# A change to a kernel

A Trainium2 kernel in raw Bass. Each change is traced through the code before it is run; then its result is given, and at the end why.

## The inputs

From the reference program:

~~~python
D_MODEL = 1024
BATCH = 1
SEQ = 512
DEPTH = 2
DEC_BATCH = 1
DEC_SEQ = 64
PAST_LEN = 512
CHUNK = 64
Q_BLOCK = 128
HEAD_DIM = 64
N_HEADS = (3 * D_MODEL // 4) // HEAD_DIM
MIX_WIDTH = N_HEADS * HEAD_DIM
MEM_WIDTH = D_MODEL // 4
N_MEM_HEADS = MEM_WIDTH // HEAD_DIM
N_MEM = 256
D_FF = -(-8 * D_MODEL // (3 * 256)) * 256
N_FOX = (DEPTH + 1) // 2
N_SB = DEPTH // 2
FOX_IN = 3 * MIX_WIDTH + N_HEADS + MEM_WIDTH
SB_IN = 3 * MIX_WIDTH + MEM_WIDTH
EPS = 1e-6
SCALE = HEAD_DIM ** -0.5
kernel_name = "fox_stickbreak_memory_streaming_step"
_drawn_inputs = setup_inputs
def setup_inputs(seed: int = 0) -> dict:
    key = jax.random.key(seed)
    ks = jax.random.split(key, 24)
    nrm = lambda k, shape, s=1.0: jax.random.normal(k, shape, jnp.float32) * s
    return {
        "x_prompt": nrm(ks[0], (BATCH, SEQ, D_MODEL)),
        "x_sample": nrm(ks[1], (DEC_BATCH, DEC_SEQ, D_MODEL)),
        "mem_prompt": nrm(ks[2], (BATCH, N_MEM, D_MODEL)),
        "cache_fox_k": nrm(ks[3], (N_FOX, DEC_BATCH, PAST_LEN, N_HEADS, HEAD_DIM)),
        "cache_fox_v": nrm(ks[4], (N_FOX, DEC_BATCH, PAST_LEN, N_HEADS, HEAD_DIM)),
        "cache_fox_logf": jax.nn.log_sigmoid(2.0 + nrm(ks[5], (N_FOX, DEC_BATCH, PAST_LEN, N_HEADS))),
        "cache_sb_k": nrm(ks[6], (N_SB, DEC_BATCH, PAST_LEN, N_HEADS, HEAD_DIM)),
        "cache_sb_v": nrm(ks[7], (N_SB, DEC_BATCH, PAST_LEN, N_HEADS, HEAD_DIM)),
        "cache_mem_k": nrm(ks[8], (DEPTH, DEC_BATCH, N_MEM, N_MEM_HEADS, HEAD_DIM)),
        "cache_mem_v": nrm(ks[9], (DEPTH, DEC_BATCH, N_MEM, N_MEM_HEADS, HEAD_DIM)),
        "g_mix": 1.0 + nrm(ks[10], (DEPTH, D_MODEL), 0.02),
        "w_in_fox": nrm(ks[11], (N_FOX, D_MODEL, FOX_IN), D_MODEL ** -0.5),
        "b_f": 2.0 + nrm(ks[12], (N_FOX, N_HEADS), 0.5),
        "w_in_sb": nrm(ks[13], (N_SB, D_MODEL, SB_IN), D_MODEL ** -0.5),
        "g_mem": 1.0 + nrm(ks[14], (DEPTH, D_MODEL), 0.02),
        "w_mem_kv": nrm(ks[15], (DEPTH, D_MODEL, 2 * MEM_WIDTH), D_MODEL ** -0.5),
        "w_out": nrm(ks[16], (DEPTH, MIX_WIDTH + MEM_WIDTH, D_MODEL), (MIX_WIDTH + MEM_WIDTH) ** -0.5),
        "g_ffn": 1.0 + nrm(ks[17], (DEPTH, D_MODEL), 0.02),
        "w_gate_up": nrm(ks[18], (DEPTH, D_MODEL, 2 * D_FF), D_MODEL ** -0.5),
        "w_down": nrm(ks[19], (DEPTH, D_FF, D_MODEL), D_FF ** -0.5),
        "g_final": 1.0 + nrm(ks[20], (D_MODEL,), 0.02),
    }
def setup_inputs(seed=0):
    import zlib
    import numpy as np
    out = dict(_drawn_inputs(seed))
    spreads = {}
    factors = {'g_mem': 2.76, 'g_ffn': 2.871, 'g_final': 8.632, 'cache_sb_k': 8.0, 'cache_sb_v': 3.172}
    for name, (base, spread) in spreads.items():
        noise = np.random.default_rng([zlib.crc32(name.encode()), seed]).standard_normal(out[name].shape)
        drawn = base * np.exp(spread * noise) if base else spread * noise
        out[name] = __import__('jax').numpy.asarray(drawn.astype(out[name].dtype))
    for name, factor in factors.items():
        out[name] = (out[name] * factor).astype(out[name].dtype)
    return out
~~~

## The kernel

This version passes the check below. Parts that the changes do not touch are left out, as marked.

~~~python
from contextlib import ExitStack
import concourse.bass as bass
import concourse.mybir as mybir
import numpy as np
from concourse.alu_op_type import AluOpType as ALU
F32 = mybir.dt.float32
F32R = mybir.dt.float32r
BF16 = mybir.dt.bfloat16
ACT = mybir.ActivationFunctionType
AX = mybir.AxisListType.X
P = 128
D_MODEL = 1024
SEQ = 512
DEC = 64
# ... lines 15 to 17 left out
HEADS = 12
# ... lines 19 to 24 left out
TOK = DEC + SEQ
HALF = TOK // 2
KT = D_MODEL // P
FT = D_FF // P
PAIRS = HEADS // 2
MEM_PAIRS = MEM_HEADS // 2
QT = SEQ // P
MB = N_MEM // P
KEYS_S = PAST + DEC
SLAB = KT * P
IN_TILES = 2 + 3 * PAIRS
OUT_TILES = KT
GU_TILES = 2 * FT
CHUNKS = (6, 8, 8)
CHUNK0 = (0, 6, 14)
OUT_PAIRS = KT // 2
PRODUCTS = 7
LAYER_UNITS = FT + len(CHUNKS) * OUT_PAIRS
LAYER_PRODUCTS = LAYER_UNITS * PRODUCTS
RING = 3
QCOLS = 4 * P
MKV_TILES = 4
MKV_SLABS = DEPTH * MKV_TILES
# ... lines 48 to 54 stand in the diff
SPARE = range(2, MKV_SLABS)
X_BESIDE = ((), (), (0, 1), (2,), (3,), (4,), (5,), (6, 7))
def at_least(eng, sem, value):
    if not (isinstance(value, int) and value <= 0):
        eng.wait_ge(sem, value)
def build(nc, x_t, mem_t, w_mkv, w_in, w_f, w_out, w_gu, w_dn, gains, b_f, ck, cv, clf, cmk, cmv,
# ... lines 61 to 67 left out
    gain = sb("gain", [P, 7 * KT])
# ... lines 69 to 77 left out
    eps = sb("eps", [P, 1])
# ... lines 79 to 82 left out
    at = lambda name, shape, dt=F32: sb(name, shape, dt, region)
# ... lines 84 to 100 left out
    o_hi = at("o_hi", [P, KT, TOK], F32R)
    o_lo = at("o_lo", [P, KT, TOK], F32R)
    w1_raw = at("w1_raw", [P, 2, SLAB])
    w1_hi = [at(f"w1_hi{i}", [P, SLAB], F32R) for i in range(2)]
    w1_lo = [at(f"w1_lo{i}", [P, SLAB], F32R) for i in range(2)]
# ... lines 106 to 134 left out
    f_new = sb("f_new", [P, 8, HALF])
# ... lines 136 to 145 left out
    psum = lambda name, shape: ctx.enter_context(nc.psum_tensor(name, shape, F32))
    acc = psum("acc", [P, 2, 2, 512])
    score = psum("score", [P, 2, 512])
    turned = psum("turned", [P, 512])
    out_ps = psum("out_ps", [P, 512])
    sem = lambda name: ctx.enter_context(nc.semaphore(name))
# ... lines 152 to 161 left out
    slab_done = sem("slab_done")
    acc_free = sem("acc_free")
# ... lines 164 to 175 left out
    cache_in = [sem(f"cache_in{i}") for i in range(2)]
    cum_in = [sem(f"cum_in{i}") for i in range(2)]
# ... lines 178 to 183 stand in the diff
    sq_added = sem("sq_added")
    rstd_made = sem("rstd_made")
# ... lines 186 to 200 left out
    gained = sem("gained")
    x7_summed = sem("x7_summed")
    x7_hi_made = sem("x7_hi_made")
    x7_lo_made = sem("x7_lo_made")
    kept = sem("kept")
    gate_summed = sem("gate_summed")
    gated = sem("gated")
    silu_made = sem("silu_made")
    gate_made = [sem(f"gate_made{i}") for i in range(2)]
    up_made = sem("up_made")
    prod_made = [sem(f"prod_made{i}") for i in range(2)]
    f_summed = sem("f_summed")
    tail_summed = sem("tail_summed")
    fhi_made = sem("fhi_made")
    flo_made = sem("flo_made")
# ... lines 216 to 219 left out
    sums_made = sem("sums_made")
    dhi_made = sem("dhi_made")
    plain_lo = sem("plain_lo")
    sum_lo = sem("sum_lo")
    d_done = sem("d_done")
    x_added = sem("x_added")
# ... lines 226 to 230 left out
    def raw(s, par, cols=SLAB):
# ... lines 232 to 240 left out
    def halves(tile):
        return tile.rearrange("p (h c) -> p h c", h=2)
# ... lines 243 to 253 left out
        def __init__(self, layer, half, par, mem=False, tiles=(), spread=(0,) * UNITS, fill=0, last=False, counts=None,
                     offset=0):
# ... lines 256 to 314 left out
        last = Call(layer, ATTNS // 2 - 1, 1, False, [(IN_TILES - 1, "v"), (IN_TILES, "o"), (IN_TILES + 1, "o")],
                    (2, 2, 1, 1, 3, 1, 1, 1, 0) + (1,) * 7, last=True, counts=(5, 7, 7), offset=3)
# ... lines 317 to 324 left out
    class Unit:
        def __init__(self, index):
# ... lines 327 to 341 left out
            self.tail = self.gate and at == count - 1
            self.tile = CHUNK0[self.chunk] + self.odd * self.pairs + self.k
            self.before_chunk = (self.index - at) * PRODUCTS
# ... lines 345 to 358 stand in the diff
    def gate_of(h):
        return ffn_b[:, 1 + h, :]
    def copied(u, s):
# ... lines 362 to 370 stand in the diff
        return summed(u, r)
    def f_base(layer, chunk):
        return sum(3 * n // 2 + 3 for n in CHUNKS) * layer + sum(3 * n // 2 + 3 for n in CHUNKS[:chunk])
    def f_count(u, k, block):
        base = f_base(u.layer, u.chunk) + 3 * k
        if block < 2:
            return base + 1
        if k == u.pairs - 1:
            return base + 2 + TAIL_BLOCKS.index(block)
        return base + (2 if block < 4 else 3)
    def f_done(u):
        return f_base(u.layer, u.chunk) + 3 * u.k
    def f_sums(u):
        return u.layer * sum(3 * n // 2 - 2 for n in CHUNKS) + sum(3 * n // 2 - 2 for n in CHUNKS[:u.chunk]) \
            + 3 * u.k + u.odd
    X7_LOWS = 2 * QT - 1 + len(TAIL_BLOCKS)
# ... lines 387 to 394 left out
        def slab(s, par, src, cols=SLAB):
# ... lines 396 to 436 left out
        for layer in range(DEPTH):
# ... lines 438 to 498 left out
        for i, cols in enumerate((slice(HALF, TOK), slice(0, HALF))):
# ... lines 500 to 507 left out
    def _(pool):
        def low(s, par, cols=SLAB):
# ... lines 510 to 542 left out
        for layer in range(DEPTH):
            s0 = layer_slab(layer)
# ... lines 545 to 552 left out
            def plain(u, r):
                n = u.index * PRODUCTS + r
                pool.wait_ge(dhi_made, n + 1)
                pool.tensor_tensor(d_lo[:, n % RING, 0:u.cols], weight(u, r),
                                   d_hi[:, n % RING, 0:u.cols].bitcast(F32), ALU.subtract).then_inc(plain_lo, 1)
# ... lines 558 to 586 stand in the diff
                    pool.wait_ge(wlo_made, s0 + IN_TILES + 3)
                else:
# ... lines 589 to 613 stand in the diff
    @block.tensor
    def _(pe):
        def passes(s, par, k, hi, lo, out, first, last):
# ... lines 617 to 619 left out
            for n, (w, a) in enumerate(parts):
                for h, (c0, c1) in enumerate(cuts):
                    mm = pe.matmul(out[h][:, 0:c1 - c0], w[:, k * P:(k + 1) * P], a[:, c0:c1],
# ... lines 623 to 626 left out
        def begin(s, t):
            pe.wait_ge(wlo_made, s + 1)
            at_least(pe, acc_free, t - 1)
        def product(s, t, par, out, hi, lo, before=None):
            begin(s, t)
            for k in range(KT):
                if before is not None:
                    before(k)
                mm = passes(s, par, k, hi[:, k, :], lo[:, k, :], out, k == 0, k == KT - 1)
            mm.then_inc(slab_done, 1)
# ... lines 637 to 702 left out
        def turn_blocks(n, tile, blocks, beside=None):
# ... lines 704 to 808 left out
        for layer in range(DEPTH):
# ... lines 810 to 815 left out
            if layer == 0:
                pe.wait_ge(wf_lo_made, 1)
                pe.wait_ge(score_free, LAYER_USE[layer] + 2)
                for h in range(2):
                    for k in range(KT):
                        parts = ((wf_hi, xg_hi), (wf_hi, xg_lo), (wf_lo, xg_hi))
                        for n, (w, a) in enumerate(parts):
                            mm = pe.matmul(score[0:HEADS, h, 0:HALF], w[:, k * HEADS:(k + 1) * HEADS],
                                           a[:, k, h * HALF:(h + 1) * HALF],
                                           start=(k == 0 and n == 0), stop=(k == KT - 1 and n == 2))
                    mm.then_inc(score_ready, 1)
# ... lines 827 to 829 left out
            calls(pe, layer, attention)
            so, to = s0 + IN_TILES, t0 + IN_TILES
# ... lines 832 to 838 stand in the diff
                                 skip_group_check=True)
            def mean_half(u, h):
                use = attn_use(layer, ATTNS) + h
                if h == 0:
                    pe.wait_ge(sq_added, (KT - 1) * (2 * layer + 2))
                pe.wait_ge(score_free, use)
                pe.matmul(score[:, 1 - u.index % 2, 0:HALF], mean, sumsq[:, h * HALF:(h + 1) * HALF],
                          start=True, stop=True).then_inc(score_ready, 1)
            pe.wait_ge(score_free, attn_use(layer, ATTNS))
            for prev, u, nxt in layer_units(layer):
                before_prev = units[u.index - 2] if u.at > 1 else None
                for r in range(PRODUCTS):
                    n, bank, f = u.index * PRODUCTS + r, u.bank(r), F_OF[r]
# ... lines 852 to 858 stand in the diff
                        else:
                            pe.wait_ge(x_added, (before_prev.d + 1) * PRODUCTS)
                    elif r == 0 and prev is not None:
                        pe.wait_ge(score_free, attn_use(layer, ATTNS) + 2)
                    elif r == 1 and prev is None:
                        pe.wait_ge(acc_free, to + OUT_TILES)
# ... lines 865 to 881 stand in the diff
                    for k in range(u.kts):
                        if u.gate and prev is None:
                            pe.wait_ge(x7_lo_made, x7_count(layer, k, f))
                        if not u.gate and u.m == 0 and k in (0, u.kts - 1):
                            pe.wait_ge(flo_made, f_count(u, k if k else u.kts - 2, f))
                        hi, lo = (w[:, n % RING, k * P:(k + 1) * P] for w in (d_hi, d_lo))
                        a_hi, a_lo = (x7_hi, x7_lo) if u.gate else (f_hi, f_lo)
                        for i, (w, a) in enumerate(((hi, a_hi), (hi, a_lo), (lo, a_hi))):
# ... lines 890 to 897 stand in the diff
        mean_of(0, sumsq[:, :], True, False)
        mean_of(0, work_c[:, 0, :], False, False)
# ... lines 900 to 902 left out
    def _(act):
        def high(s, par, cols=SLAB):
# ... lines 905 to 910 left out
        def factor(use, width=TOK):
# ... lines 912 to 916 left out
        def split_x(norm, m, g):
            if norm:
                last = units[norm // 2 * LAYER_UNITS - OUT_PAIRS + m // 2].d
                act.wait_ge(x_added, last * PRODUCTS + 6 + m % 2)
            if g is not None:
                act.activation(xg_hi[:, m, :], x[:, m, :], ACT.Copy,
                               scale=gain[:, g * KT + m:g * KT + m + 1]).then_inc(xhi_made, 1)
            square(norm, m, m)
        def square(norm, t, m):
            if t > 2:
                act.wait_ge(sq_added, (KT - 1) * norm + t - 2)
            out = sumsq[:, :] if t == 0 else work_c[:, t % 2, :]
            act.activation(out, x[:, m, :], ACT.Square).then_inc(sq_made, 1)
# ... lines 930 to 1055 left out
        for layer in range(DEPTH):
            s0 = layer_slab(layer)
# ... lines 1058 to 1073 left out
            def d_high(u, r):
                n = u.index * PRODUCTS + r
# ... lines 1076 to 1082 stand in the diff
                else:
                    act.wait_ge(sums_made, sum_count(u, r))
                act.activation(d_hi[:, n % RING, 0:u.cols], weight(u, r), ACT.Copy).then_inc(dhi_made, 1)
# ... lines 1086 to 1119 stand in the diff
                if sums:
                    act.wait_ge(f_summed, f_sums(u) + sums)
                if u.k == 0 and not u.odd:
# ... lines 1123 to 1133 stand in the diff
                for m, h, added in blocks:
                    cols = slice(h * HALF, (h + 1) * HALF)
                    act.wait_ge(x_added, base + added)
                    act.wait_ge(sq_added, (KT - 1) * 2 * DEPTH + m - 2)
                    act.activation(work_c[:, m % 2, cols], x[:, m, cols], ACT.Square).then_inc(sq_made, 1)
            def rstd_half(h):
                out = rstd[:, h * HALF:(h + 1) * HALF]
                act.wait_ge(score_ready, attn_use(layer, ATTNS) + h + 1)
                act.activation(out, score[:, 1 - units[layer * LAYER_UNITS].index % 2, 0:HALF], ACT.Ln, bias=eps[:, :]) \
                    .then_inc(score_free, 1)
                act.drain()
# ... lines 1145 to 1213 stand in the diff
                    high(layer_slab(layer + 1) + t, t)
                if down and u.m == 0:
                    act.preload_act_table_set("natural_log_exp_and_others")
                if u.gate:
                    silu(u, 1)
            if layer < DEPTH - 1:
# ... lines 1220 to 1226 stand in the diff
            act.activation(out, (turned if h else score[:, 0, :])[:, 0:HALF], ACT.Ln, bias=eps[:, :])
            act.drain()
            act.activation(out, out, ACT.Exp, scale=-0.5).then_inc(rstd_made, 1)
    @block.vector
    def _(dve):
        def x_low(norm, m, g):
            dve.wait_ge(xhi_made, KT * (norm // 2) + m + 1)
            dve.scalar_tensor_tensor(out=xg_lo[:, m, :], in0=x[:, m, :],
                                     scalar=gain[:, g * KT + m:g * KT + m + 1],
                                     in1=xg_hi[:, m, :].bitcast(F32), op0=ALU.mult,
                                     op1=ALU.subtract).then_inc(xlo_made, 1)
# ... lines 1238 to 1284 left out
        def queries(slab, tpar, par, scale, stick=False):
# ... lines 1286 to 1387 left out
        for layer in range(DEPTH):
# ... lines 1389 to 1410 left out
            queries(s0 + 1, 1, 1, -SCALE).then_inc(qkv_ready, 1)
            dve.drain()
            dve.sem_inc(acc_free, 1)
            calls(dve, layer, attention)
# ... lines 1415 to 1449 stand in the diff
                elif s == 1:
                    dve.wait_ge(sums_made, u.index * 4 + 1)
                    dve.tensor_tensor(copied(u, 2), copied(u, 1), a11, ALU.subtract).then_inc(sums_made, 1)
                elif s == 2:
                    dve.tensor_tensor(copied(u, 3), a11, a21, ALU.subtract).then_inc(sums_made, 1)
                else:
                    dve.wait_ge(a12_in, 16 * (u.index + 1))
                    dve.wait_ge(sums_made, u.index * 4 + 3)
                    dve.tensor_tensor(copied(u, 0), a12, copied(u, 2), ALU.subtract).then_inc(sums_made, 1)
            def copy_room(u):
                return d_raw[:, 0, 0:u.cols], copied(u, 0), d_raw[:, 2, 0:u.cols], d_raw[:, 3 + u.index % 2, 0:u.cols]
            def d_low(u, r):
                n = u.index * PRODUCTS + r
                dve.wait_ge(dhi_made, n + 1)
                dve.tensor_tensor(d_lo[:, n % RING, 0:u.cols], weight(u, r),
                                  d_hi[:, n % RING, 0:u.cols].bitcast(F32), ALU.subtract).then_inc(sum_lo, 1)
# ... lines 1466 to 1493 stand in the diff
                dve.wait_ge(gate_made[h], u.g + 1)
                if h:
                    dve.wait_ge(up_made, u.g + 1)
                else:
# ... lines 1498 to 1586 stand in the diff
            for k in range(KT):
                dve.scalar_tensor_tensor(out=x[:, k, cols], in0=x[:, k, cols],
                                         scalar=gain[:, 6 * KT + k:6 * KT + k + 1], in1=rstd[:, cols],
# ... lines 1590 to 1592 left out
    rows, cols = w.shape
# ... lines 1594 to 1676 left out
~~~

## The check

Each version is built for the chip and then run in the instruction-level simulator with its race detector on. The run must end, and the outputs must be finite and agree with the reference within bounds. A version can fail by a data race, a semaphore race, a deadlock, NaN or inf, wrong values, a read of memory that it has not written, or a refusal by the build. The simulator fills memory that was never written with NaN and refuses most reads of bytes that still belong to an earlier tile.

## Change 1, to the kernel above

~~~diff
--- before.py
+++ after.py
@@ -48,7 +48,7 @@
 LAYER_TILES = IN_TILES + OUT_TILES
 LAYER_SLABS = IN_TILES + OUT_TILES
 OUT_ORDER = (0, 4, 1, 5, 2, 6, 3, 7)
-TAIL_BLOCKS = (2, 4, 5, 3, 6)
+TAIL_BLOCKS = (4, 2, 5, 3, 6)
 ATTNS = MEM_PAIRS + PAIRS
 UNITS = 2 * QT + 1
 C_ID, C_MEAN, C_FOX, C_FOXS, C_SBN, C_SBNS, C_END = 0, 128, 256, 384, 448, 576, 640
@@ -178,6 +178,7 @@
     kv_stored = sem("kv_stored")
     mem_stored = sem("mem_stored")
     x_new = sem("x_new")
+    out_half = sem("out_half")
     xhi_made = sem("xhi_made")
     xlo_made = sem("xlo_made")
     sq_made = sem("sq_made")
@@ -345,14 +346,14 @@
         def bank(self, r):
             if r % 2 == 0:
                 return score[:, self.index % 2, 0:HALF]
-            return turned[:, 0:HALF] if r == 1 else out_ps[:, 0:HALF]
+            return (turned if (r == 3) == (self.index % 2 == 0) else out_ps)[:, 0:HALF]
     units = [Unit(index) for index in range(DEPTH * LAYER_UNITS)]
     def layer_units(layer):
         mine = units[layer * LAYER_UNITS:(layer + 1) * LAYER_UNITS]
         return zip([None] + mine[:-1], mine, mine[1:] + [None])
-    PLAIN = (0, 1, 6)
-    F_OF = (0, 2, 4, 1, 5, 3, 6)
-    ADD_TO = ((0, 0), (0, 0), (0, 1), (1, 1), (1, 1), (0, 1), (1, 0))
+    PLAIN = (0, 3, 6)
+    F_OF = (0, 1, 4, 2, 5, 3, 6)
+    ADD_TO = ((0, 0), (1, 1), (0, 1), (0, 0), (1, 1), (0, 1), (1, 0))
     ffn_a, ffn_b = (t[:, :, :].rearrange("p a (h c) -> p (a h) c", h=2) for t in (work_a, work_b))
     def kept_of(n):
         return ffn_a[:, n, :] if n < 4 else ffn_b[:, 0, :]
@@ -362,9 +363,9 @@
         n = (u.index + s) % 4
         return acc[:, n // 2, n % 2, 0:u.cols]
     def summed(u, r):
-        return copied(u, {2: 2, 3: 1, 4: 3, 5: 0}[r])
+        return copied(u, {1: 1, 2: 2, 4: 3, 5: 0}[r])
     def sum_count(u, r):
-        return u.index * 4 + {2: 2, 3: 1, 4: 3, 5: 4}[r]
+        return u.index * 4 + {1: 2, 2: 2, 4: 3, 5: 4}[r]
     def weight(u, r):
         if r in PLAIN:
             return d_raw[:, (0, 2, 3 + u.index % 2)[PLAIN.index(r)], 0:u.cols]
@@ -558,29 +559,32 @@
             def f_low(u, own, src):
                 pool.tensor_tensor(f_lo[:, own, u.k, :], src, f_hi[:, own, u.k, :].bitcast(F32), ALU.subtract) \
                     .then_inc(flo_made, 1)
-            def f_blocks(u):
+            def f_sum(u):
                 pool.wait_ge(prod_made[0], u.g + 1)
                 pool.wait_ge(prod_made[1], u.g + 1)
-                made = f_base(u.layer, u.chunk) + 3 * u.k
-                sums = f_sums(u)
-                if not u.odd:
+                if u.odd:
+                    pool.tensor_tensor(f_new[:, 5:7, :], f_new[:, 4:5, :].to_broadcast([P, 2, HALF]),
+                                       f_new[:, 1:3, :], ALU.subtract).then_inc(f_summed, 1)
+                else:
                     pool.tensor_tensor(f_new[:, 1, :], f_new[:, 2, :], f_new[:, 0, :], ALU.subtract) \
                         .then_inc(f_summed, 1)
-                    pool.wait_ge(fhi_made, made + 1)
+            def f_last_sum(u):
+                pool.wait_ge(f_summed, f_sums(u) + 1)
+                pool.tensor_tensor(f_new[:, 7, :], f_new[:, 3, :], f_new[:, 5, :], ALU.subtract).then_inc(f_summed, 1)
+            def f_first_low(u):
+                made = f_base(u.layer, u.chunk) + 3 * u.k
+                pool.wait_ge(fhi_made, made + u.odd + 1)
+                if u.odd:
+                    f_low(u, slice(2, 4), f_new[:, 3:5, :])
+                else:
                     f_low(u, slice(0, 2), f_new[:, 0:2, :])
-                    return
-                pool.tensor_tensor(f_new[:, 5:7, :], f_new[:, 4:5, :].to_broadcast([P, 2, HALF]), f_new[:, 1:3, :],
-                                   ALU.subtract).then_inc(f_summed, 1)
-                pool.wait_ge(f_summed, sums + 1)
-                pool.tensor_tensor(f_new[:, 7, :], f_new[:, 3, :], f_new[:, 5, :], ALU.subtract).then_inc(f_summed, 1)
-                pool.wait_ge(fhi_made, made + 2)
-                f_low(u, slice(2, 4), f_new[:, 3:5, :])
-                pool.wait_ge(fhi_made, made + 3)
+            def f_last_low(u):
+                pool.wait_ge(fhi_made, f_base(u.layer, u.chunk) + 3 * u.k + 3)
                 f_low(u, slice(4, 7), f_new[:, 5:8, :])
-            def f_tail(u):
+            def f_tail(u, blocks):
                 made = f_base(u.layer, u.chunk) + 3 * u.k + 2
-                for n, own in enumerate(TAIL_BLOCKS):
-                    pool.wait_ge(fhi_made, made + n)
+                for own in blocks:
+                    pool.wait_ge(fhi_made, made + TAIL_BLOCKS.index(own))
                     f_low(u, own, f_new[:, own + 1, :])
             for t in range(OUT_TILES):
                 if t == 2:
@@ -589,25 +593,33 @@
                     low(s0 + IN_TILES + t, t % 2)
                 if t:
                     add_square(2 * layer + 1, t - 1)
-            for r in (0, 1):
-                plain(units[layer * LAYER_UNITS], r)
+            plain(units[layer * LAYER_UNITS], 0)
             add_square(2 * layer + 1, KT - 1)
             for prev, u, nxt in layer_units(layer):
                 last = u.chunk == len(CHUNKS) - 1 and not u.gate
+                gated_before = prev is not None and prev.gate and not prev.tail
                 if prev is not None and prev.tail:
-                    f_tail(prev)
-                elif prev is not None and prev.gate:
-                    f_blocks(prev)
+                    f_tail(prev, (4, 2))
+                elif gated_before:
+                    f_sum(prev)
+                plain(u, 3)
+                if prev is not None and prev.tail:
+                    f_tail(prev, (5, 3, 6))
+                elif gated_before:
+                    if prev.odd:
+                        f_last_sum(prev)
+                    f_first_low(prev)
                 if last and u.m:
                     for n in range(2 * u.m - 2, 2 * u.m):
                         add_square(2 * layer + 2, n)
                 plain(u, 6)
+                if nxt is not None:
+                    plain(nxt, 0)
+                if gated_before and prev.odd:
+                    f_last_low(prev)
                 if last and layer < DEPTH - 1 and u.m >= OUT_PAIRS - 2:
                     t = u.m - OUT_PAIRS + 2
                     low(layer_slab(layer + 1) + t, t)
-                if nxt is not None:
-                    plain(nxt, 0)
-                    plain(nxt, 1)
             if layer < DEPTH - 1:
                 for n in range(KT - 2, KT):
                     add_square(2 * layer + 2, n)
@@ -832,7 +844,13 @@
             for t in range(2, OUT_TILES - 1):
                 product(so + t, to + t, t % 2, banks(t % 2), o_hi, o_lo)
             pe.wait_ge(turned_free, 2 * DEPTH + (layer + 1) * LAYER_ROUNDS)
-            product(so + OUT_TILES - 1, to + OUT_TILES - 1, 1, (turned, out_ps), o_hi, o_lo)
+            begin(so + OUT_TILES - 1, to + OUT_TILES - 1)
+            for h, bank in ((1, out_ps), (0, turned)):
+                for k in range(KT):
+                    for n, (w, a) in enumerate(((w1_hi, o_hi), (w1_hi, o_lo), (w1_lo, o_hi))):
+                        mm = pe.matmul(bank[:, 0:HALF], w[1][:, k * P:(k + 1) * P], a[:, k, h * HALF:(h + 1) * HALF],
+                                       start=(k == 0 and n == 0), stop=(k == KT - 1 and n == 2))
+                mm.then_inc(out_half if h else slab_done, 1)
             def mean_of(h, squares, first, last):
                 bank = turned if h else score[:, 0, :]
                 return pe.matmul(bank[:, 0:HALF], mean, squares[:, h * HALF:(h + 1) * HALF], start=first, stop=last,
@@ -852,7 +870,7 @@
                     if r in PLAIN:
                         pe.wait_ge(plain_lo, u.index * 3 + PLAIN.index(r) + 1)
                     else:
-                        pe.wait_ge(sum_lo, u.index * 4 + r - 1)
+                        pe.wait_ge(sum_lo, u.index * 4 + (r if r < 3 else r - 1))
                     if r == 0 and before_prev is not None:
                         if before_prev.gate:
                             pe.wait_ge(prod_made[0], before_prev.g + 1)
@@ -865,17 +883,17 @@
                     elif r == 1 and prev.gate:
                         pe.wait_ge(gate_made[0], prev.g + 1)
                     elif r == 1:
-                        pe.wait_ge(x_added, prev.d * PRODUCTS + 2)
+                        pe.wait_ge(x_added, prev.d * PRODUCTS + 4)
                     elif r == 3 and prev is not None and prev.gate:
                         pe.wait_ge(prod_made[1], prev.g + 1)
                     elif r == 3 and prev is not None:
                         pe.wait_ge(x_added, prev.d * PRODUCTS + 6)
                     if r in (2, 4, 5, 6) and not u.gate:
-                        pe.wait_ge(x_added, u.d * PRODUCTS + r - 1)
+                        pe.wait_ge(x_added, u.d * PRODUCTS + {2: 1, 4: 3, 5: 2, 6: 5}[r])
                     elif r == 6:
                         pe.wait_ge(up_made, u.g + 1)
                     elif r in (2, 4, 5):
-                        pe.wait_ge(kept, u.g * 3 + {2: 1, 4: 2, 5: 3}[r])
+                        pe.wait_ge(kept, u.g * 3 + {2: 1, 4: 3, 5: 2}[r])
                     if r == 6 and u.index == DEPTH * LAYER_UNITS - 1:
                         pe.wait_ge(sq_added, (KT - 1) * 2 * DEPTH + KT - 3)
                         mean_of(1, sumsq[:, :], True, False)
@@ -890,8 +908,8 @@
                             mm = pe.matmul(bank, w, a[:, f, k, :], start=(k == 0 and i == 0 and r in (0, 1, 3)),
                                            stop=(k == u.kts - 1 and i == 2), skip_group_check=True)
                     mm.then_inc(d_done, 1)
-                    if prev is None and r in (2, 4):
-                        mean_half(u, r // 4)
+                    if prev is None and r in (2, 3):
+                        mean_half(u, r - 2)
         pe.wait_ge(sq_made, KT * 2 * DEPTH + KT + 1)
         mean_of(1, work_c[:, 0, :], False, False)
         mean_of(1, work_c[:, 1, :], False, True).then_inc(score_ready, 1)
@@ -1076,7 +1094,7 @@
                 at_least(act, d_done, n - RING + 1)
                 if r == 0:
                     act.wait_ge(a1_in, 16 * (u.index + 1))
-                elif r == 1:
+                elif r == 3:
                     act.wait_ge(a12_in, 16 * (u.index + 1))
                 elif r == 6:
                     act.wait_ge(a22_in[u.index % 2], 16 * (u.index // 2 + 1))
@@ -1086,34 +1104,42 @@
             def copy_a21(u):
                 act.wait_ge(a1_in, 16 * (u.index + 1))
                 if u.at:
-                    act.wait_ge(sum_lo, (u.index - 1) * 4 + 2)
+                    act.wait_ge(sum_lo, (u.index - 1) * 4 + 1)
                 else:
-                    act.wait_ge(x_new, KT * layer + KT - 1)
+                    act.wait_ge(x_new, (KT + 1) * layer + KT - 1)
                 act.activation(copied(u, 0), d_raw[:, 1, 0:u.cols], ACT.Copy).then_inc(a21_copied, 1)
             def gain_x(t):
                 m, odd = OUT_ORDER[t], t % 2
-                act.wait_ge(x_new, KT * layer + t + 1)
+                act.wait_ge(x_new, (KT + 1) * layer + t + 1)
                 at_least(act, x7_lo_made, layer * X7_LOWS + t - odd)
                 out = f_new[:, 3:5, :] if odd else f_new[:, 0:3:2, :]
                 g = (4 + layer) * KT + m
                 act.activation(out, halves(x[:, m, :]), ACT.Copy, scale=gain[:, g:g + 1]).then_inc(gained, 1)
+            def gain_half(h):
+                m = OUT_ORDER[KT - 1]
+                act.wait_ge(x_new, (KT + 1) * layer + KT + 1 - h)
+                if h:
+                    act.wait_ge(x7_lo_made, layer * X7_LOWS + KT - 2)
+                g = (4 + layer) * KT + m
+                act.activation(f_new[:, 3 + h, :], x[:, m, h * HALF:(h + 1) * HALF], ACT.Copy,
+                               scale=gain[:, g:g + 1]).then_inc(gained, 1)
             def x7_high(t):
                 k, odd = divmod(t, 2)
                 own, src = (slice(2, 7), f_new[:, 3:8, :]) if odd else (slice(0, 2), f_new[:, 0:2, :])
-                act.wait_ge(x7_summed, layer * (KT + 1) + t + 1)
+                act.wait_ge(x7_summed, layer * (KT + 2) + t + 1)
                 act.activation(x7_hi[:, own, k, :], src, ACT.Copy).then_inc(x7_hi_made, 1)
             def x7_tail(own):
-                if own < 4:
-                    act.wait_ge(gained, KT * (layer + 1))
+                if own in (2, 3):
+                    act.wait_ge(gained, (KT + 1) * layer + KT + (own == 2))
                 else:
-                    act.wait_ge(x7_summed, layer * (KT + 1) + KT + own // 6)
+                    act.wait_ge(x7_summed, layer * (KT + 2) + KT + {4: 0, 5: 1, 6: 2}[own])
                 act.activation(x7_hi[:, own, QT - 1, :], f_new[:, own + 1, :], ACT.Copy).then_inc(x7_hi_made, 1)
             def keep(u, n):
-                act.wait_ge(d_done, u.index * PRODUCTS + (1, 3, 4)[n])
-                act.activation(kept_of(n), u.bank((0, 2, 3)[n]), ACT.Copy).then_inc(kept, 1)
+                act.wait_ge(d_done, u.index * PRODUCTS + n + 1)
+                act.activation(kept_of(n), u.bank(n), ACT.Copy).then_inc(kept, 1)
             def silu(u, h):
                 act.wait_ge(gated, u.g * 2 + h + 1)
-                act.activation(u.bank(5 if h else 1), gate_of(h), ACT.Silu).then_inc(silu_made, 1)
+                act.activation(u.bank(5 if h else 3), gate_of(h), ACT.Silu).then_inc(silu_made, 1)
             def f_high(u, own, src, sums):
                 act.wait_ge(prod_made[0], u.g + 1)
                 act.wait_ge(prod_made[1], u.g + 1)
@@ -1123,11 +1149,12 @@
                     at_least(act, d_done, u.before_chunk)
                 act.activation(f_hi[:, own, u.k, :], src, ACT.Copy).then_inc(fhi_made, 1)
             def f_tail(u, own):
-                act.wait_ge(prod_made[0], u.g + 1)
-                if own > 2:
+                if own == 2:
+                    act.wait_ge(prod_made[0], u.g + 1)
+                elif own == 3:
                     act.wait_ge(prod_made[1], u.g + 1)
-                if own > 3:
-                    act.wait_ge(tail_summed, u.layer * 2 * len(CHUNKS) + u.chunk * 2 + (2 if own == 6 else 1))
+                else:
+                    act.wait_ge(tail_summed, (u.layer * len(CHUNKS) + u.chunk) * 3 + own - 3)
                 act.activation(f_hi[:, own, u.k, :], f_new[:, own + 1, :], ACT.Copy).then_inc(fhi_made, 1)
             def last_squares(blocks):
                 base = units[-1].d * PRODUCTS
@@ -1145,69 +1172,67 @@
                 act.activation(out, out, ACT.Exp, scale=-0.5).then_inc(rstd_made, 1)
             act.wait_ge(kv_stored, 32 * PAIRS * (layer + 1))
             first = units[layer * LAYER_UNITS]
-            for t in range(OUT_TILES):
+            for t in range(OUT_TILES - 1):
                 if t < OUT_TILES - 2:
                     high(s0 + IN_TILES + t + 2, t % 2)
                 gain_x(t)
-                if t < OUT_TILES - 1:
-                    square(2 * layer + 1, t, OUT_ORDER[t])
-                    x7_high(t)
-                if t == OUT_TILES - 2:
-                    copy_a21(first)
-                    d_high(first, 0)
-                    d_high(first, 1)
-                    d_high(first, 2)
+                square(2 * layer + 1, t, OUT_ORDER[t])
+                x7_high(t)
+            copy_a21(first)
+            d_high(first, 0)
+            d_high(first, 1)
+            gain_half(1)
+            x7_tail(4)
+            d_high(first, 2)
+            gain_half(0)
             x7_tail(2)
-            x7_tail(4)
             square(2 * layer + 1, KT - 1, OUT_ORDER[KT - 1])
             for own in (5, 3, 6):
                 x7_tail(own)
             for prev, u, nxt in layer_units(layer):
                 down = u.chunk == len(CHUNKS) - 1 and not u.gate
+                tail = prev is not None and prev.tail
+                gated_before = prev is not None and prev.gate and not prev.tail
                 if prev is not None:
                     d_high(u, 2)
-                if prev is not None and prev.tail:
+                if tail:
+                    f_tail(prev, 4)
                     f_tail(prev, 2)
-                    f_tail(prev, 4)
                 if u.gate:
                     keep(u, 0)
                 d_high(u, 3)
-                if prev is not None and prev.tail:
+                if tail:
                     f_tail(prev, 5)
-                elif prev is not None and prev.gate:
-                    if prev.odd:
-                        f_high(prev, slice(2, 4), f_new[:, 3:5, :], 0)
-                    else:
-                        f_high(prev, slice(0, 2), f_new[:, 0:2, :], 1)
+                elif gated_before and prev.odd:
+                    f_high(prev, slice(2, 4), f_new[:, 3:5, :], 0)
+                elif gated_before:
+                    f_high(prev, slice(0, 2), f_new[:, 0:2, :], 1)
+                if u.gate:
+                    keep(u, 1)
+                d_high(u, 4)
+                if tail:
+                    f_tail(prev, 3)
+                    f_tail(prev, 6)
+                if nxt is not None:
+                    copy_a21(nxt)
+                if down and u.m:
+                    split_x(2 * layer + 2, 2 * u.m - 2, 1 if layer == 0 else None)
+                if u.gate:
+                    keep(u, 2)
+                d_high(u, 5)
                 if prev is None:
                     rstd_half(0)
-                d_high(u, 4)
-                if prev is not None and prev.tail:
-                    f_tail(prev, 3)
-                    f_tail(prev, 6)
-                elif prev is not None and prev.gate and prev.odd:
+                if gated_before and prev.odd:
                     f_high(prev, slice(4, 7), f_new[:, 5:8, :], 2)
-                if u.gate and prev is not None:
-                    silu(u, 0)
-                if u.gate:
-                    keep(u, 1)
-                d_high(u, 5)
-                if nxt is not None:
-                    copy_a21(nxt)
-                if u.gate:
-                    keep(u, 2)
+                if down and u.m:
+                    split_x(2 * layer + 2, 2 * u.m - 1, 1 if layer == 0 else None)
+                d_high(u, 6)
                 if prev is None:
                     rstd_half(1)
-                d_high(u, 6)
-                if prev is None:
+                if u.gate:
                     silu(u, 0)
-                if down and u.m:
-                    split_x(2 * layer + 2, 2 * u.m - 2, 1 if layer == 0 else None)
                 if nxt is not None:
                     d_high(nxt, 0)
-                if down and u.m:
-                    split_x(2 * layer + 2, 2 * u.m - 1, 1 if layer == 0 else None)
-                if nxt is not None:
                     d_high(nxt, 1)
                 if down and layer < DEPTH - 1 and u.m >= OUT_PAIRS - 2:
                     t = u.m - OUT_PAIRS + 2
@@ -1220,7 +1245,7 @@
                 for m in range(KT - 2, KT):
                     split_x(2 * layer + 2, m, 1)
             else:
-                last_squares(((KT - 2, 0, 2), (KT - 1, 1, 5), (KT - 2, 1, 6), (KT - 1, 0, 7)))
+                last_squares(((KT - 2, 0, 4), (KT - 1, 1, 5), (KT - 2, 1, 6), (KT - 1, 0, 7)))
         for i, h in enumerate((1, 0)):
             out = rstd[:, h * HALF:(h + 1) * HALF]
             act.wait_ge(score_ready, LAYER_USE[DEPTH] + i + 1)
@@ -1415,35 +1440,49 @@
             def residual(t):
                 m = OUT_ORDER[t]
                 dve.wait_ge(slab_done, s0 + IN_TILES + t + 1)
-                if t < OUT_TILES - 1:
-                    dve.tensor_tensor(halves(x[:, m, :]), acc[:, t % 2, :, 0:HALF], halves(x[:, m, :]),
-                                      ALU.add).then_inc(x_new, 1)
-                else:
-                    for bank, cols in ((turned, slice(0, HALF)), (out_ps, slice(HALF, TOK))):
-                        last = dve.tensor_tensor(x[:, m, cols], bank[:, 0:HALF], x[:, m, cols], ALU.add)
-                    last.then_inc(x_new, 1)
+                dve.tensor_tensor(halves(x[:, m, :]), acc[:, t % 2, :, 0:HALF], halves(x[:, m, :]),
+                                  ALU.add).then_inc(x_new, 1)
                 dve.drain()
                 dve.sem_inc(acc_free, 1)
+            def residual_half(h):
+                out = x[:, OUT_ORDER[KT - 1], h * HALF:(h + 1) * HALF]
+                if h:
+                    dve.wait_ge(out_half, layer + 1)
+                else:
+                    dve.wait_ge(slab_done, s0 + IN_TILES + OUT_TILES)
+                dve.tensor_tensor(out, (out_ps if h else turned)[:, 0:HALF], out, ALU.add).then_inc(x_new, 1)
             def x7_sum(t):
-                dve.wait_ge(gained, KT * layer + t + 1)
+                dve.wait_ge(gained, (KT + 1) * layer + t + 1)
                 if t % 2 == 0:
                     dve.tensor_tensor(f_new[:, 1, :], f_new[:, 2, :], f_new[:, 0, :], ALU.subtract) \
                         .then_inc(x7_summed, 1)
                     return
-                second = dve.tensor_tensor(f_new[:, 5:7, :], f_new[:, 4:5, :].to_broadcast([P, 2, HALF]),
-                                           f_new[:, 1:3, :], ALU.subtract)
-                if t == OUT_TILES - 1:
-                    second.then_inc(x7_summed, 1)
-                    return
+                dve.tensor_tensor(f_new[:, 5:7, :], f_new[:, 4:5, :].to_broadcast([P, 2, HALF]),
+                                  f_new[:, 1:3, :], ALU.subtract)
                 dve.drain()
                 dve.tensor_tensor(f_new[:, 7, :], f_new[:, 3, :], f_new[:, 5, :], ALU.subtract).then_inc(x7_summed, 1)
+            def x7_tail_sum(own):
+                one, two = {4: (4, 1), 5: (4, 2), 6: (3, 5)}[own]
+                if own == 4:
+                    dve.wait_ge(gained, (KT + 1) * layer + KT)
+                elif own == 6:
+                    dve.wait_ge(gained, (KT + 1) * layer + KT + 1)
+                    dve.wait_ge(x7_summed, layer * (KT + 2) + KT)
+                dve.tensor_tensor(f_new[:, own + 1, :], f_new[:, one, :], f_new[:, two, :], ALU.subtract) \
+                    .then_inc(x7_summed, 1)
+            def x7_tail_low(own):
+                dve.wait_ge(x7_hi_made, layer * X7_LOWS + KT + TAIL_BLOCKS.index(own))
+                x7_low(KT - 1, own, f_new[:, own + 1, :])
             def x7_low(t, own, src):
                 k = t // 2
                 dve.tensor_tensor(x7_lo[:, own, k, :], src, x7_hi[:, own, k, :].bitcast(F32),
                                   ALU.subtract).then_inc(x7_lo_made, 1)
             def d_sum(u, s):
                 a11, a21, a12, a22 = copy_room(u)
+                if s < 3 and u.at:
+                    dve.wait_ge(sum_lo, u.index * 4 - 2 + s)
                 if s == 0:
+                    at_least(dve, sums_made, u.index * 4)
                     dve.wait_ge(a21_copied, u.index + 1)
                     dve.wait_ge(a22_in[u.index % 2], 16 * (u.index // 2 + 1))
                     dve.tensor_tensor(copied(u, 1), a21, a22, ALU.add).then_inc(sums_made, 1)
@@ -1466,28 +1505,28 @@
             def d_add(u, r):
                 a, h = ADD_TO[r]
                 out = x[:, 2 * u.m + a, h * HALF:(h + 1) * HALF]
-                if r in (1, 4, 5):
-                    dve.wait_ge(x_added, u.d * PRODUCTS + {1: 1, 4: 4, 5: 3}[r])
+                if r in (3, 4, 5):
+                    dve.wait_ge(x_added, u.d * PRODUCTS + r - 2)
                 dve.wait_ge(d_done, u.index * PRODUCTS + r + 1)
                 dve.tensor_tensor(out, u.bank(r), out, ALU.add).then_inc(x_added, 1)
             def gate(u, h):
-                bank = u.bank(5 if h else 1)
-                dve.wait_ge(kept, u.g * 3 + (2 if h else 1))
-                dve.wait_ge(d_done, u.index * PRODUCTS + (6 if h else 2))
-                dve.tensor_tensor(bank, bank, kept_of(1 if h else 0), ALU.add).then_inc(gate_summed, 1)
+                bank = u.bank(5 if h else 3)
+                dve.wait_ge(kept, u.g * 3 + (3 if h else 1))
+                dve.wait_ge(d_done, u.index * PRODUCTS + (6 if h else 4))
+                dve.tensor_tensor(bank, bank, kept_of(2 if h else 0), ALU.add).then_inc(gate_summed, 1)
                 if u.at == 0:
                     dve.wait_ge(rstd_made, 3 * layer + 3 + h)
                 dve.wait_ge(gate_summed, u.g * 2 + h + 1)
                 dve.tensor_tensor(gate_of(h), bank, rstd[:, h * HALF:(h + 1) * HALF], ALU.mult).then_inc(gated, 1)
             def scale_gate(u, h):
-                bank = u.bank(5 if h else 1)
+                bank = u.bank(5 if h else 3)
                 dve.wait_ge(silu_made, u.g * 2 + h + 1)
                 dve.tensor_tensor(bank if h else kept_of(4), bank, rstd[:, h * HALF:(h + 1) * HALF],
                                   ALU.mult).then_inc(gate_made[h], 1)
             def up(u):
-                dve.wait_ge(kept, u.g * 3 + 3)
+                dve.wait_ge(kept, u.g * 3 + 2)
                 dve.wait_ge(d_done, u.index * PRODUCTS + 5)
-                dve.tensor_tensor(kept_of(3), u.bank(4), kept_of(2), ALU.add).then_inc(up_made, 1)
+                dve.tensor_tensor(kept_of(3), u.bank(4), kept_of(1), ALU.add).then_inc(up_made, 1)
             def prod(u, h):
                 slot = (3, 4)[h] if u.odd else (0, 2)[h]
                 at_least(dve, flo_made, f_done(u))
@@ -1498,89 +1537,96 @@
                     dve.wait_ge(d_done, u.index * PRODUCTS + 7)
                 bank, own = (u.bank(5), kept_of(3)) if h else (u.bank(6), kept_of(4))
                 dve.tensor_tensor(f_new[:, slot, :], bank, own, ALU.mult).then_inc(prod_made[h], 1)
-            def tail_sums(u):
-                dve.wait_ge(prod_made[1], u.g + 1)
-                dve.wait_ge(flo_made, f_count(u, u.k, 0))
-                dve.tensor_tensor(f_new[:, 5:7, :], f_new[:, 4:5, :].to_broadcast([P, 2, HALF]), f_new[:, 1:3, :],
-                                  ALU.subtract).then_inc(tail_summed, 1)
-                dve.wait_ge(prod_made[0], u.g + 1)
-                dve.wait_ge(tail_summed, u.layer * 2 * len(CHUNKS) + u.chunk * 2 + 1)
-                dve.tensor_tensor(f_new[:, 7, :], f_new[:, 3, :], f_new[:, 5, :], ALU.subtract).then_inc(tail_summed, 1)
+            def tail_sum(u, own):
+                one, two = {4: (4, 1), 5: (4, 2), 6: (3, 5)}[own]
+                made = (u.layer * len(CHUNKS) + u.chunk) * 3
+                if own == 4:
+                    dve.wait_ge(prod_made[1], u.g + 1)
+                    dve.wait_ge(flo_made, f_count(u, u.k, 0))
+                elif own == 6:
+                    dve.wait_ge(prod_made[0], u.g + 1)
+                    dve.wait_ge(tail_summed, made + 1)
+                dve.tensor_tensor(f_new[:, own + 1, :], f_new[:, one, :], f_new[:, two, :], ALU.subtract) \
+                    .then_inc(tail_summed, 1)
             dve.wait_ge(kv_stored, 32 * PAIRS * (layer + 1))
             first = units[layer * LAYER_UNITS]
-            for t in range(OUT_TILES):
+            for t in range(OUT_TILES - 1):
                 residual(t)
                 if t == 0:
                     low(s0 + IN_TILES + 2)
                 x7_sum(t)
-                if t < OUT_TILES - 1:
-                    own, src = (slice(2, 7), f_new[:, 3:8, :]) if t % 2 else (slice(0, 2), f_new[:, 0:2, :])
-                    dve.wait_ge(x7_hi_made, layer * X7_LOWS + t + 1)
-                    x7_low(t, own, src)
-                if t == OUT_TILES - 2:
-                    for s in range(3):
-                        d_sum(first, s)
-                    d_low(first, 2)
-            for n, own in enumerate(TAIL_BLOCKS):
-                dve.wait_ge(x7_hi_made, layer * X7_LOWS + KT + n)
-                x7_low(KT - 1, own, f_new[:, own + 1, :])
-                if n == 1:
-                    dve.wait_ge(x7_summed, layer * (KT + 1) + KT)
-                    dve.tensor_tensor(f_new[:, 7, :], f_new[:, 3, :], f_new[:, 5, :], ALU.subtract) \
-                        .then_inc(x7_summed, 1)
+                own, src = (slice(2, 7), f_new[:, 3:8, :]) if t % 2 else (slice(0, 2), f_new[:, 0:2, :])
+                dve.wait_ge(x7_hi_made, layer * X7_LOWS + t + 1)
+                x7_low(t, own, src)
+            for n in range(3):
+                d_sum(first, n)
+            d_low(first, 1)
+            residual_half(1)
+            x7_tail_sum(4)
+            x7_tail_low(4)
+            d_low(first, 2)
+            residual_half(0)
+            dve.drain()
+            dve.sem_inc(acc_free, 1)
+            x7_tail_low(2)
+            x7_tail_sum(5)
+            x7_tail_sum(6)
             for prev, u, nxt in layer_units(layer):
                 down = u.chunk == len(CHUNKS) - 1 and not u.gate and layer < DEPTH - 1
                 if prev is not None:
-                    if not prev.gate:
+                    if prev.gate:
+                        prod(prev, 0)
+                    else:
                         d_add(prev, 6)
-                    elif not prev.tail:
-                        prod(prev, 0)
                     d_low(u, 2)
+                    if prev.tail:
+                        tail_sum(prev, 5)
+                        tail_sum(prev, 6)
+                else:
+                    x7_tail_low(5)
+                    x7_tail_low(3)
                 if not u.gate:
                     d_add(u, 0)
                 d_sum(u, 3)
-                d_low(u, 3)
-                if u.gate and prev is not None:
-                    gate(u, 0)
-                elif not u.gate:
+                if prev is None:
+                    x7_tail_low(6)
+                if not u.gate:
                     d_add(u, 1)
                 d_low(u, 4)
-                if u.gate and prev is not None:
-                    scale_gate(u, 0)
-                elif not u.gate:
+                if nxt is not None:
+                    d_sum(nxt, 0)
+                if not u.gate:
                     d_add(u, 2)
                 d_low(u, 5)
-                if u.gate and prev is None:
+                if nxt is not None:
+                    d_sum(nxt, 1)
+                if u.gate:
                     gate(u, 0)
-                if not u.gate:
+                else:
                     d_add(u, 3)
                 if nxt is not None:
-                    d_sum(nxt, 0)
-                    d_sum(nxt, 1)
+                    d_sum(nxt, 2)
                 if u.gate:
                     up(u)
+                    scale_gate(u, 0)
                 else:
                     d_add(u, 4)
                 if down and u.m:
-                    x_low(2 * layer + 2, 2 * u.m - 2, 1)
-                    x_low(2 * layer + 2, 2 * u.m - 1, 1)
+                    x_low(2 * layer + 2, u.m - 1, 1)
+                if u.gate:
+                    gate(u, 1)
+                else:
+                    d_add(u, 5)
                 if nxt is not None:
-                    d_sum(nxt, 2)
-                if not u.gate:
-                    d_add(u, 5)
-                    continue
-                if prev is None:
-                    scale_gate(u, 0)
-                gate(u, 1)
-                scale_gate(u, 1)
+                    d_low(nxt, 1)
+                if u.gate:
+                    scale_gate(u, 1)
+                    prod(u, 1)
                 if u.tail:
-                    prod(u, 0)
-                prod(u, 1)
-                if u.tail:
-                    tail_sums(u)
+                    tail_sum(u, 4)
             d_add(units[(layer + 1) * LAYER_UNITS - 1], 6)
             if layer < DEPTH - 1:
-                for n in range(KT - 2, KT):
+                for n in range(OUT_PAIRS - 1, KT):
                     x_low(2 * layer + 2, n, 1)
         for i, cols in enumerate((slice(HALF, TOK), slice(0, HALF))):
             dve.wait_ge(rstd_made, 3 * DEPTH + 2 + i)
~~~

### Trace

1. Hunks in order.
- `TAIL_BLOCKS` becomes (4,2,5,3,6).
- New semaphore `out_half`.
- `bank(r)`: odd products alternate between `turned` and `out_ps` by unit parity.
- `PLAIN`, `F_OF`, `ADD_TO`, `summed`, `sum_count`: products 1 and 3 trade places.
- Pool: `f_blocks` is split into sum and low parts, and `plain(nxt, 1)` becomes `plain(u, 3)`.
- PE: the last output tile is done by halves; waits on `sum_lo`, `x_added`, `kept` are renumbered; `mean_half` runs after r=2 and r=3.
- ACT: `gain_half`, `keep`, `silu`, `f_tail` and the queue order; `x_new`, `gained` and `x7_summed` get new totals; `last_squares` gets new counts.
- DVE: `residual_half`, `x7_tail_sum`, `x7_tail_low`, waits in `d_sum`, `d_add`, `gate`, `up`, `tail_sum`, and the unit loop order.

2. Arithmetic of the swap. The old pairs were r1: f2, (0,0) and r3: f1, (1,1). The new ones are r1: f1, (1,1), sum copy 1, and r3: f2, (0,0), plain a12. Product 5 still accumulates on product 1's new bank (start only for r in 0,1,3). Even index: r1 and r5 in `out_ps`, r3 in `turned`. Odd index: r1 and r5 in `turned`, r3 in `out_ps`. The algebra is preserved.

3. Do the reads of a bank end before its next write? For down units PE waits `{2: 1, 4: 3, 5: 2, 6: 5}[r]`: r2 after add 0, r4 after add 2, r5 after add 1, r6 after add 4, each the last reader of that bank. Next unit's r1 lands in the previous unit's r3 bank and waits `prev.d * PRODUCTS + 4` or `gate_made[0]`; its r3 lands in the previous r5 bank and waits +6 or `prod_made[1]`. These match for products. `d_add` waits r-2: r3 on add 0, r4 on add 1, r5 on add 2, the same x cells.

4. Gate units. `keep(u, n)` reads banks 0, 1, 2 at `d_done` +1, +2, +3. PE r2 waits kept 1, r5 kept 2, r4 kept 3. `gate(u,0)` adds bank 3 and kept 0; `gate(u,1)` bank 5 and kept 2; `up` bank 4 and kept 1. Before overwrites, kept 1 is protected by PE r6's `up_made`, and kept 0 and 2 by `silu(prev, 1)` preceding on ACT. No hole.

5. Weight sums. `sum_lo` order is r=1,2,4,5, giving 1..4, and PE's `(r if r < 3 else r - 1)` gives 1,2,3,4. `d_sum(u, s)` waits `u.index * 4 - 2 + s`: s=0 reuses `copied(prev, 2)`, whose read by `d_low(prev, 2)` ends at 4i-2 and whose later read by `d_sum(prev, 3)` is covered by the new wait for `sums_made` at `u.index * 4`; s=1's slot is freed at 4i-1; s=2's at 4i. `copy_a21` reuses `copied(prev, 1)`, freed at 4(i-1)+1. The `d_raw` refill waits stand in left-out lines, so they are not judged.

6. Last output tile. h=1 goes to `out_ps` with `out_half`, h=0 to `turned` with `slab_done`. `residual_half(1)` gives `x_new` 9l+8, half 0 gives 9l+9. `gain_half` waits KT+1-h = 8 and 9. `gained` totals 9 per layer, `x7_summed` 7+3=10; tails 4,5,6 wait +8,+9,+10. `f_new[4]` is overwritten only after six lows, which include t=5. First unit indices 0 and 34 are even, so r1 uses `out_ps` and r3 `turned`; r1's `acc_free` wait at `to + OUT_TILES` follows both residual halves. `x7_count` is left out.

7. Could the first unit deadlock? PE runs r2, then `mean_half(u, 0)`, r3, then `mean_half(u, 1)`, which needs `rstd_half(0)`. ACT reaches that after `d_high(u, 5)`, needing `d_done` +3, already given by r2, and sum 4, issued early by DVE. `rstd_half(1)` follows `d_high(u, 6)`, needing +4, given by r3. DVE's `gate(u, 0)` waits for the first half. No cycle appears.

8. Feed-forward tail. `tail_summed` counts three per chunk; ACT waits own-3 = 1,2,3. Pool's and ACT's order 4,2,5,3,6 matches `TAIL_BLOCKS.index`. `f_last_low(prev)` now follows `plain(nxt, 0)`. ACT issues `f_high(prev, slice(4, 7), ...)` before `d_high(nxt, 0)`, and `prod(u, 1)` needs `silu(u, 1)`, later still. No cycle.

9. Final squares. (6,0) is cell (0,0), last added by r3, +4; (7,1) is r4, +5; (6,1) is r5, +6; (7,0) is r6, +7. All agree with the new `ADD_TO`.

10. Other users of the swapped banks: does `mean_of` still find `turned` idle? At `r == 6 and u.index == DEPTH * LAYER_UNITS - 1`, PE waits `sq_added` and issues `mean_of(1, sumsq[:, :], True, False)`. Inside, `bank = turned if h else score[:, 0, :]`, so this writes `turned[:, 0:HALF]` with start set. FT is the sum of `CHUNKS`, 22; `LAYER_UNITS` is 22+3*4=34; the last index is 67, odd. For r=5, `(r == 3) == (self.index % 2 == 0)` is False == False, true, so bank(5) is `turned`. Before the change it was `out_ps`.

11. What orders DVE's read of product 5 before that write? `d_add(u, 5)` waits `d_done` 67*7+6, reads `turned`, and makes `x_added` u.d*7+6. PE at r=6 waited only `u.d * PRODUCTS + 5`, which covers adds 0 to 4. `sq_added` at 28+5 covers squares through m=5, from the previous down unit, so it does not involve this add. `plain_lo` needs `d_high(u, 6)`, whose ring wait is on an earlier `d_done`. Nothing orders the pair: PE may issue the mean matmul straight after product 5 while DVE is starting or streaming its read. The Trainium skill's PSUM page says that a TensorE write and a VectorE read on one bank and quadrant at once is a collision, and start replaces the data. So product 5's contribution may also be lost.

12. Weighing. Steps 2 to 9 close on the printed lines. Step 11 is an unordered write and read of `turned` near the kernel's end, present on every schedule as a missing edge, though value damage depends on timing. The race detector should report it before an output comparison could. The expected result is a data race between PE's `mean_of(1, ...)` in the last unit and DVE's `d_add(u, 5)`.

Verdict before the run: it fails with a data race (chance of passing: 5 in 100).

### Result

The version failed with a data race.

~~~text
PsumBankConflict: PSUM bank conflict (core 0): DVE READ(turned) and the earlier PE WRITE(turned) both use PSUM bank 6, partitions 0-31, and nothing orders them: the earlier instruction is PE instruction #9355 and engine DVE is only synchronized with PE instructions through #9354.
Prior Instruction I-12992 :  PE Matmult wait:S[sq_added]>=33 out=[dt.float32@turned_set:[[512, 128], [1, 288]]] in=[dt.float32@sumsq_set+288:[[576, 128], [1, 288]], dt.float32@cst_set+128:[[640, 128], [1, 128]]] start_tensor_calc=True stop_tensor_calc=False tile_size=(128, 128) tile_position=(0, 0) 
Current Instruction I-21757 : DVE TensorTensor wait:S[d_done]>=475 out=[dt.float32@x_set+3744:[[4608, 128], [1, 288]]] in=[dt.float32@turned_set:[[512, 128], [1, 288]], dt.float32@x_set+3744:[[4608, 128], [1, 288]]] op=AluOpType.add  update:S[x_added]++1
~~~

## Trying a fix

Step 11 found this fault. The earlier PE WRITE(turned), #9355 waiting on sq_added>=33, is mean_of(1, ...); the DVE read waiting on d_done>=475 is d_add(u, 5). PE lacks a wait for that add's x_added count, 23 * 7 + 6 = 167.

~~~diff
--- before.py
+++ after.py
@@ -896,4 +896,5 @@
                         pe.wait_ge(kept, u.g * 3 + {2: 1, 4: 3, 5: 2}[r])
                     if r == 6 and u.index == DEPTH * LAYER_UNITS - 1:
+                        pe.wait_ge(x_added, u.d * PRODUCTS + 6)
                         pe.wait_ge(sq_added, (KT - 1) * 2 * DEPTH + KT - 3)
                         mean_of(1, sumsq[:, :], True, False)
~~~

The new wait puts the read of turned in d_add(u, 5) before the mean matmul that overwrites it. That add needs product 5, already issued, and nothing from product 6, so no cycle is added. The later increment by d_add(u, 6) follows product 6 and so this wait. The final means keep their banks and counts. The remaining risk is a fault in the closing lines that the conflict hid, or wrong values; it looks small. Chance of passing: 90 in 100.

The patched version passed the check.

The run confirms that the added wait removes the conflict on `turned`, and it shows no second fault in the simulator; the patched version was not run on a chip. It cures the fault and keeps the whole change. It gives up one overlap: in the last unit, product 6, which reads nothing from `turned`, also waits for add 5. Issuing the wait and `mean_of(1, sumsq[:, :], True, False)` after product 6 would leave that product free of the wait; that order was not run.

## Why change 1 failed

The rule is that a PE write into a PSUM bank, with start or without, must be ordered after every earlier read that another engine makes of the same bank and quadrant. PE's wait on `x_added` supplies that order only if its count includes the add that reads the bank.

In the passing kernel `turned` held product 1 and product 5 was in `out_ps`, so the wait for five adds at `r == 6` covered add 1, the last reader of `turned`.

A chip is exposed too: the Trainium skill's PSUM page says that a TensorE write and a VectorE read overlapping on one bank and quadrant raise `PSUM_COLLISION`, and the hardware does not arbitrate. `start` would also overwrite the unread sum. Chip timing: not run.

The trace in hindsight. The forecast was right. Steps 10 and 11 decided it, and both hold: the bank of product 5 in the last unit, and a PE wait that stops at add 4. The ring wait of `d_high(u, 6)`, which step 11 leaves without a number, is for a `d_done` of 473, so it does not hold PE until add 5 is done. The `d_raw` refill waits (step 5) and `x7_count` (step 6) rested on left-out lines; the patched version leaves both alone and passes, which settles them for the simulator only. No second fault showed.

To carry over. When a change makes a product's PSUM bank depend on unit parity, recompute the bank in every unit where something else uses those banks, the last one included, and check that each such write is ordered, by its own wait or by a chain of waits, after the last earlier read of the bank.
